# A change to a kernel

A Trainium2 kernel in raw Bass. Each change is traced through the code before it is run; then its result is given, and at the end why.

## The inputs

From the reference program:

~~~python
D_MODEL = 1024
BATCH = 1
SEQ = 512
DEPTH = 1
RWKV_HEADS = 8
RWKV_HEAD_DIM = 64
RWKV_DIM = RWKV_HEADS * RWKV_HEAD_DIM
RWKV_W_LORA = 64
RWKV_A_LORA = 64
RWKV_G_LORA = 128
RWKV_GN_EPS = 64e-5
MLA_HEADS = 8
MLA_Q_LORA = 256
MLA_KV_LORA = 128
MLA_NOPE_DIM = 64
MLA_ROPE_DIM = 32
MLA_V_DIM = 64
MLA_DIM = MLA_HEADS * MLA_V_DIM
ROPE_BASE = 10000.0
DIFF_HEADS = 4
DIFF_QK_DIM = 64
DIFF_V_DIM = 2 * DIFF_QK_DIM
DIFF_DIM = DIFF_HEADS * DIFF_V_DIM
REL_BUCKETS = 32
REL_MAX_DISTANCE = 128
D_FF = 2816
CONV_WIDTH = 3
N_BRANCHES = 3
Q_BLOCK = 128
NORM_EPS = 1e-6
RWKV_COLS = 3 * RWKV_DIM + RWKV_W_LORA + RWKV_A_LORA + RWKV_G_LORA
MLA_COLS = MLA_Q_LORA + MLA_KV_LORA + MLA_ROPE_DIM
DIFF_COLS = 2 * (DIFF_HEADS * 2 * DIFF_QK_DIM) + DIFF_DIM
GATE_COLS = N_BRANCHES * D_MODEL
IN_COLS = RWKV_COLS + MLA_COLS + DIFF_COLS + GATE_COLS
IN_SPLITS = (RWKV_COLS, RWKV_COLS + MLA_COLS, RWKV_COLS + MLA_COLS + DIFF_COLS)
DEPTH_2 = 2
HEAD_DIM = 64
NSA_HEADS = 8
def setup_inputs(seed=0):
    out = dict(first_inputs(seed))
    for name, value in second_inputs(seed + 1).items():
        if name != "x":
            out[name + "_2"] = value
    return out
def setup_inputs(seed=0):
    import zlib
    import numpy as np
    out = dict(_drawn_inputs(seed))
    spreads = {}
    factors = {'b_gate': 2.701,
     'rwkv_w2': 42.75,
     'rwkv_a0': 5.14,
     'rwkv_k_k': 21.028,
     'rwkv_k_a': 3.632,
     'rwkv_ln_w': 15.892,
     'rwkv_ln_b': 42.897,
     'mla_q_norm': 8.0,
     'mla_kv_norm': 8.0,
     'diff_subln': 12.096,
     'ffn_conv_b': 12.802,
     'cmp_pe_2': 8.0,
     'gm_ln_g_2': 4.086,
     'gm_ln_b_2': 4.77,
     'gm_bs_2': 3.224,
     'norm_ffn': 5.568}
    for name, (base, spread) in spreads.items():
        noise = np.random.default_rng([zlib.crc32(name.encode()), seed]).standard_normal(out[name].shape)
        drawn = base * np.exp(spread * noise) if base else spread * noise
        out[name] = jnp.asarray(drawn.astype(out[name].dtype))
    for name, factor in factors.items():
        out[name] = (out[name] * factor).astype(out[name].dtype)
    return out
~~~

## The kernel

This version passes the check below. Parts that the changes do not touch are left out, as marked.

~~~python
import itertools
import math
from contextlib import ExitStack
import numpy as np
import concourse.bass as bass
from concourse import mybir
F32 = mybir.dt.float32
F32R = mybir.dt.float32r
BF16 = mybir.dt.bfloat16
I32 = mybir.dt.int32
ALU = mybir.AluOpType
ACT = mybir.ActivationFunctionType
AX = mybir.AxisListType.X
MUL, ADD, SUB, MAX = ALU.mult, ALU.add, ALU.subtract, ALU.max
T = 512
D = 1024
# ... lines 17 to 70 left out
    at, off = 0, {}
# ... lines 72 to 86 left out
AHEAD = (2, 3, 6, 7)
# ... lines 88 to 96 left out
        self.at = {}
# ... lines 98 to 121 left out
        self.points.at[point] = (self.engine_sem, self.points.value[self.engine_sem])
    def wait_ge(self, *point):
        if self.points.known is not None:
            self.reached(*self.points.known[point])
    def own(self):
        self.reached(self.engine_sem, self.points.value[self.engine_sem])
# ... lines 128 to 131 left out
def fe(cols, name, idx, kt, rows=None):
    return [(name, idx, c128(k * 128) if rows is None else rows[k * 128:(k + 1) * 128], cols) for k in range(kt)]
def finish(steps):
    for _ in steps:
        pass
def chained(*gens):
    for g in gens:
        yield from g
        yield
def weave(main, side, pace=(1,)):
    for _, n in zip(main, itertools.cycle(pace)):
        for _ in range(n):
            next(side, None)
        yield
    for _ in side:
        yield
# ... lines 148 to 155 left out
def pipeline(n, stages, offsets):
    for step in range(n + max(offsets)):
        for f, o in zip(stages, offsets):
            if 0 <= step - o < n:
                f(step - o)
        yield
# ... lines 162 to 172 left out
class Memory:
    def __init__(self, nc, ctx, tag):
        self.nc = nc
        self.at = 16512
# ... lines 177 to 187 left out
        self.X = self.tiles("X", 8)
        self.HH, self.HL = self.tiles("HH", 8, F32R), self.tiles("HL", 8, F32R)
        self.nrm_at = self.at
        self.nrm = self.tiles("nrm", 6)
# ... lines 192 to 204 left out
        self.rkv, self.rs, self.S, self.U = [], [], [], []
        for i in range(2):
            self.rkv.append([(t if i and n != "rr" else r)(f"{n}{i}", 512) for n in ("rr", "rk", "rv")])
            self.rs.append({n: r(f"{n}{i}", 512) for n in RWKV})
            self.rs[i].update({n: self.rs[i][of] for n, of in ALSO.items()})
            self.S.append(r(f"S{i}", 64))
# ... lines 211 to 224 stand in the diff
        self.MH, self.ML = self.tiles("MH", 3, F32R, self.nrm_at), self.tiles("ML", 3, F32R, self.nrm_at + 3 * t4)
        assert r.at[0] <= top - 4 * 1280 * 4
        r = self.room(self.base + 12 * t4)
# ... lines 228 to 236 left out
        lo, hi = self.room(self.base), self.room(self.base + 8 * t4)
# ... lines 238 to 261 left out
        self.cP, self.gates = [c[:, 128 * g:128 * g + 128] for g in range(2)], c[:, 256:352]
# ... lines 263 to 269 left out
        self.tmp = [t[:, part(h)] for t in self.nrm[3:6] for h in range(2)]
        self.ps = [ctx.enter_context(nc.psum_tensor(f"ps{i}_{tag}", [128, T], F32))[:, :] for i in range(8)]
    def sb(self, name, cols, dt=F32, at=None):
        off = self.at if at is None else at
        size = cols * (2 if dt == BF16 else 4)
        if at is None:
            self.at += (size + 63) // 64 * 64
        return self.nc.alloc_sbuf_tensor_at(name, [128, cols], dt, offset=off).ap()
# ... lines 278 to 286 left out
        take.at = end
# ... lines 288 to 295 left out
    def C(self, name, a=0, b=None):
        at, n = self.koff[name]
        return self.kc[:, at + a:at + (n if b is None else b)]
    def V(self, name, i):
        at, n = self.voff[name]
        assert i < n
        return self.vec[:, at + i:at + i + 1]
    def Vs_(self, name):
        at, n = self.voff[name]
# ... lines 305 to 307 left out
        self.at = 0
    def pad(self):
        self.at = (self.at + 7) // 8 * 8
def drawn(gen, side, n):
    for _ in gen:
        for _ in range(n):
            next(side, None)
    for _ in range(n):
        next(side, None)
def part(h):
    return slice(256 * h, 256 * h + 256)
# ... lines 319 to 324 left out
class Pe:
# ... lines 326 to 329 left out
        self.turn, self.holds = {}, {}
    def bank(self, key, ring):
        i = self.turn[ring] = self.turn.get(ring, -1) + 1
        return self.claim(key, ring[i % len(ring)])
    def claim(self, key, b):
        if b in self.holds:
            self.w.wait_ge("free", self.holds[b])
        self.holds[b] = key
        self.banks[key] = b
        return self.m.ps[b]
    def mm(self, out, lhsT, rhs, start, stop, *points):
        i = self.e.matmul(out, lhsT, rhs, start=start, stop=stop, skip_group_check=True)
        if points:
            i.then_inc(*self.w.done(*points))
    def weights(self, spec):
# ... lines 345 to 349 left out
        cols = slice(j * 128, j * 128 + 128)
# ... lines 351 to 357 left out
    def linear(self, key, specs, hi, lo, ready, ring):
        out = self.bank(key, ring)
        n = len(specs)
        for i, s in enumerate(specs):
            wh, wl, used = self.weights(s)
            if ready:
                self.w.wait_ge(*ready[i])
            self.mm(out, wh, hi[i], i == 0, False)
            self.mm(out, wh, lo[i], False, False)
            end = [key] if i == n - 1 else []
            self.mm(out, wl, hi[i], False, i == n - 1, *end, *used)
            if i % 2 and not end:
                yield
    def three_linear(self, keys, specs, hi, lo, norm, ring):
        at = (self.turn.get(ring, -1) + 1) % len(ring)
        order = sorted(ring[at:] + ring[:at], key=lambda b: b == self.late)[:3]
        self.turn[ring] = ring.index(order[2])
# ... lines 375 to 416 left out
    def wide(self, key, specs, hi, lo, ready, ring, n=512):
        out = [self.bank(key + (tb,), ring) for tb in range(4)]
        for i, (name, idx, rows, cols) in enumerate(specs):
# ... lines 420 to 434 left out
    def sums(self, key, i, n, sq, ring=(7,)):
        if i == 0:
            self.sum_bank = self.bank(("sums", key), ring)
        self.w.wait_ge("sq", key, i)
        self.mm(self.sum_bank, self.m.C("ones"), sq[i % 2], i == 0, i == n - 1, ("sums", key, i), *([("sums", key)] if i == n - 1 else []))
# ... lines 440 to 485 left out
    def early(self):
        m = self.m
        base = 1792
        cols = [c128(base + i * 128) for i in range(3)] + [np.tile(np.arange(base + 384, base + 416), 4)]
        keys = [("cq", i) for i in range(3)] + [("kr",)]
        for key, c in zip(keys + [("dqk", i) for i in range(4)], cols + [c128(base + 416 + i * 128) for i in range(4)]):
# ... lines 492 to 506 left out
    def rwkv_front(self, st, q, fill):
# ... lines 508 to 510 left out
        ring, yb = ((2, 3), (4,)) if st == 0 else ((5, 6), (7,))
# ... lines 512 to 545 left out
        def side():
# ... lines 547 to 559 left out
            w.wait_ge(q, "scaled")
# ... lines 561 to 565 left out
        def inverse():
            for n in (2, 4, 8, 16, 32):
                b = self.bank((q, "NX", n), ring)
                w.wait_ge(q, "NTm", n)
                w.wait_ge(q, "X", n)
# ... lines 571 to 593 left out
    def rwkv_scan(self, st, q):
        m, w, s, S, U = self.m, self.w, self.m.rs[st], self.m.S[st], self.m.U[st]
        rr = m.rkv[st][0]
        ring, yb = ((2, 3), (4,)) if st == 0 else ((5, 6), (7,))
        y = self.bank((q, "Y"), yb)
        w.wait_ge(q, "W1T out")
        both = [pairs_of(p) for p in range(2)]
# ... lines 601 to 621 left out
    def rwkv_end(self, st, q):
        m, w, s = self.m, self.w, self.m.rs[st]
        ring, yb = ((2, 3), (4,)) if st == 0 else ((5, 6), (7,))
# ... lines 625 to 638 left out
    def rel_bias(self):
        m, w = self.m, self.w
        yield
# ... lines 642 to 647 stand in the diff
            cols = slice(128 * s, 128 * s + 128)
            self.mm(out[:, 0:n], m.Rh[:, cols], m.msk[g % 4][:, 0:n], s == 0, False)
            self.mm(out[:, 0:n], m.Rl[:, cols], m.msk[g % 4][:, 0:n], False, s == 7, ("mask used", g), *([("bias", g // 8)] if s == 7 else []))
# ... lines 651 to 656 left out
    def turned(self, b, P, nk, point, rows=128):
        for kt in range(nk):
            t = self.e.transpose(b[0:rows, kt * 128:(kt + 1) * 128], P[:, kt * 128:kt * 128 + rows], self.m.C("ident"))
            if kt == nk - 1:
                t.then_inc(*self.w.done(point))
    def rope(self, key, perm, x, n, ring):
        b = self.bank(("rope", key), ring)
        self.w.wait_ge("rope x", key)
        self.mm(b[:, 0:n], self.m.C(perm), x[:, 0:n], True, True, ("rope", key))
    def diff(self):
        m, w = self.m, self.w
        base = 1792 + 416
        dense = (0, 1, 2, 3)
# ... lines 670 to 676 left out
        def scores(n):
            h, i = divmod(n, 4)
            banks = [self.bank(("dS", n, mp), dense) for mp in range(2)]
            for mp in range(2):
                r = pairs_of(mp)
                self.causal(banks[mp], i, m.dq[h][r, :], m.dk[h][r, :])
            for mp in range(2):
                self.masked(banks[mp], i, ("dS", n, mp))
        def turn(n):
            b = self.bank(("dT", n), (4, 5))
            w.wait_ge("dP", n)
# ... lines 688 to 718 stand in the diff
        qr = [("lo", "q", i) for i in range(2)]
        for t2 in range(2):
            cols = np.concatenate([np.arange(h * 96 + 64, h * 96 + 96) for h in range(4 * t2, 4 * t2 + 4)])
            finish(self.linear(("qr", t2), fe(cols, "mla_w_uq", (0,), 2), m.MH, m.ML, qr, dense))
        for t4 in range(4):
            cols = np.concatenate([np.arange(h * 96, h * 96 + 64) for h in (2 * t4, 2 * t4 + 1)])
# ... lines 725 to 727 left out
        for t4 in range(4):
            cols = np.concatenate([np.arange(h * 128, h * 128 + 64) for h in (2 * t4, 2 * t4 + 1)])
# ... lines 730 to 735 left out
        def scores(k):
# ... lines 737 to 746 left out
        def turn(n):
# ... lines 748 to 750 left out
        def values(k):
# ... lines 752 to 756 left out
            for kt in range(i + 1):
                for p in range(2):
                    n = 2 * k + p
# ... lines 760 to 766 stand in the diff
                next(ahead, None)
        finish(ahead)
    def first_gate(self, k):
# ... lines 770 to 776 stand in the diff
        branches = list(enumerate(("w_branch_rwkv", "w_branch_mla", "w_branch_diff")))
        def branch(br, i):
            hs = slice(4 * br, 4 * br + 4)
            finish(self.linear(("br", br, i), fe(c128(i * 128), branches[br][1], (0,), 4), m.AH[hs], m.AL[hs], [("lo", "o", 4 * br + j) for j in range(4)], dense))
            if br == 0 and i % 2:
                h = i // 2
                b = self.bank(("dsum", h), (4, 5))
# ... lines 784 to 790 stand in the diff
        m = self.m
        hi, lo = m.merged(key)
# ... lines 793 to 798 left out
    def ffn(self, key, after, up, down):
        m = self.m
        dense = (0, 1, 2, 3, 4)
# ... lines 802 to 821 left out
    def mixer(self, l):
        m, w = self.m, self.w
        key = ("mixer", l)
        nm = ("mix_w_in_2", (l,))
        dense, wide, turns = (0, 1, 2), (4, 5, 6, 7), (3,)
        def turn(name):
            self.rope((key, name), "perm64", m.nrm[0], 512, turns)
        def lin(name, cols, before=None):
# ... lines 830 to 837 left out
        for k, _ in enumerate(self.wide((key, "gv"), vw, m.HH, m.HL, None, wide)):
            if k in (0, 2, 4):
                turn(("q", k // 2))
        kv = 512
# ... lines 842 to 856 left out
        self.e.transpose(b[:, 0:128], m.ch[:, 0:128], m.C("ident")).then_inc(*w.done((key, "cT")))
# ... lines 858 to 863 left out
        cols = np.concatenate([c128(kv + 3 * 128), c128(kv + 5 * 128), np.arange(1280, 1304), np.full(232, -1)])
# ... lines 865 to 870 left out
        for _ in range(2):
# ... lines 872 to 876 left out
        for what, br, i in BEHIND:
# ... lines 878 to 880 left out
    def nsa(self, l):
        m, w = self.m, self.w
        key = ("mixer", l)
        def scores(k):
            j, i, part = nsa_step(k)
# ... lines 886 to 899 left out
        def turn(k):
            j, i, part = nsa_step(k)
# ... lines 902 to 910 left out
        def values(k):
            j, i, part = nsa_step(k)
# ... lines 913 to 928 left out
    def gated(self, l):
        m, w = self.m, self.w
        key = ("mixer", l)
# ... lines 932 to 946 left out
        for what, br, i in BESIDE:
# ... lines 948 to 953 left out
    def gate(self, l, br, i, ring):
        m = self.m
        cols = c128(1304 + 1024 + br * 1024 + i * 128)
# ... lines 957 to 960 left out
        key = ("mixer", l)
# ... lines 962 to 1009 left out
    if br and i in AHEAD:
# ... lines 1011 to 1016 left out
class Act:
# ... lines 1018 to 1021 left out
    def ps(self, *key):
        return self.m.ps[self.banks[key if len(key) > 1 or isinstance(key[0], str) else key[0]]]
    def act(self, out, src, fn, *points, **kw):
        self.e.activation(out, src, fn, **kw).then_inc(*self.w.done(*points))
# ... lines 1026 to 1032 left out
    def spend(self, blocks):
        for i in range(blocks):
            n, j = divmod(self.cur.at, 8)
            if j == 0:
                self.split(n + NWS - 1)
            self.cur.at += 1
            if i % 2 and i < blocks - 1:
                yield
    def table(self):
        self.e.preload_act_table_set("natural_log_exp_and_others")
    def square(self, key, i, x, sq):
        if i >= 2:
            self.w.wait_ge("sums", key, i - 2)
        self.act(sq[i % 2], x, ACT.Square, ("sq", key, i))
    def square_kept(self, key, i):
        if i >= 2:
            self.w.wait_ge("sq taken", key, i - 2)
# ... lines 1050 to 1053 left out
        self.act(rs, rs, ACT.Exp, inverse, scale=-0.5)
    def root(self, key, rs, dim=D):
        self.w.wait_ge("sums", key)
        self.inverse_root(rs, self.ps("sums", key), dim, 1e-6, ("inverse std", key), ("free", ("sums", key)))
    def high(self, key, n, tmp, hi, shift=None):
        for i in range(n):
            self.w.wait_ge("scaled", key, i)
            if shift is None:
                self.act(hi[i], tmp[i % len(tmp)], ACT.Copy, ("hi", key, i))
            else:
                self.act(hi[i], tmp[i % len(tmp)], ACT.Identity, ("hi", key, i), bias=shift(i))
    def square_half(self, key, h):
        m, w = self.m, self.w
        if h == 0:
            w.wait_ge("sq taken", key, 5)
        w.wait_ge("x", key, 7, h)
        self.act(m.nrm[1][:, part(h)], m.X[7][:, part(h)], ACT.Square, ("sq", key, 7, h))
        if key == "fin":
            if h == 0:
                w.wait_ge("sq taken", "s00", 5)
            w.own()
            self.act(m.nrm[4][:, part(h)], m.nrm[1][:, part(h)], ACT.Copy, ("sq", "s00", 7, h), scale=m.nf2[:, 7:8])
    def root_half(self, key, h):
# ... lines 1077 to 1079 left out
        for k, rs, eps in roots:
            w.wait_ge("sums", k, h)
            self.act(rs[:, part(h)], self.ps("sums", k)[:, part(h)], ACT.Ln, *([("free", ("sums", k))] if h else []), scale=1.0 / D, bias=m.eps(eps))
        w.own()
        for k, rs, eps in roots:
            self.act(rs[:, part(h)], rs[:, part(h)], ACT.Exp, ("inverse std", k, h), scale=-0.5)
    def high_halves(self, key, shift=None):
        m, w = self.m, self.w
        group = sums_for(key)
        tmp, hi = m.tmp_of(key), halves(m.HH)
        w.wait_ge("inputs free", group)
        for n in range(16):
# ... lines 1092 to 1096 left out
            w.wait_ge("scaled", key, n)
# ... lines 1098 to 1107 left out
    def first_norm(self):
# ... lines 1109 to 1116 left out
        for i in range(8):
            self.w.wait_ge("scaled", "mix", i)
# ... lines 1119 to 1124 left out
    def copy(self, out, key, scale=1.0, n=512, free=True):
        self.w.wait_ge(*key)
        if free:
            self.act(out, self.ps(key)[:, 0:n], ACT.Copy, ("free", key), ("copied", key), scale=scale)
        else:
            self.act(out, self.ps(key)[:, 0:n], ACT.Copy, ("copied", key), scale=scale)
# ... lines 1131 to 1139 left out
            self.act(m.raw[0][:, 1:513], self.ps("rwkv wg", i), ACT.Copy, ("free", ("rwkv wg", i)), ("raw", "wg", i))
# ... lines 1141 to 1148 left out
        for i, key in enumerate(keys + [("dqk", i) for i in range(4)]):
# ... lines 1150 to 1179 left out
        self.act(dst, self.ps((q, name)), ACT.Copy, ("free", (q, name)), (q, name + " out"))
    def rwkv_front(self, st, q, fill):
# ... lines 1182 to 1232 left out
        def inverse():
# ... lines 1234 to 1261 left out
    def rel_bias(self):
        m, w = self.m, self.w
        yield
# ... lines 1265 to 1270 stand in the diff
                w.wait_ge("bias", g // 8)
                w.wait_ge("bias tables")
                b = self.ps("bias", g // 8)
# ... lines 1274 to 1277 left out
    def rope_x(self, key, src, x, n=512, scale=1.0):
        self.w.wait_ge(*src)
        self.act(x[:, 0:n], self.ps(src)[:, 0:n], ACT.Copy, ("free", src), ("rope x", key), scale=scale)
    def diff(self):
# ... lines 1282 to 1287 stand in the diff
            if i >= 2:
                for _ in range(32):
# ... lines 1290 to 1307 left out
        def exps(n):
            nk = (n % 4 + 1) * 128
            for mp in range(2):
                j = 2 * (n % 4) + mp
                w.wait_ge("dmax", n, mp)
                self.act(m.dP[j][:, 0:nk], m.dP[j][:, 0:nk], ACT.Exp, ("dexp", n, mp), scale=-1.0, bias=m.dst[j][:, 0:1], accum_out=m.dst[j][:, 1:2])
        def turn(n):
            nk = (n % 4 + 1) * 128
            w.wait_ge("dT", n)
# ... lines 1317 to 1348 stand in the diff
        w.wait_ge("pe diff")
        scale = 96 ** -0.5
        for t2 in range(2):
            finish(self.spend(2))
        for t4 in range(4):
            finish(self.spend(2))
            if t4 in (0, 2):
                t2 = t4 // 2
                w.wait_ge("kr turned") if t2 == 0 else w.wait_ge("qr turned", t2 - 1)
# ... lines 1358 to 1369 left out
        def exps(n):
# ... lines 1371 to 1376 left out
        def turn(n):
# ... lines 1378 to 1383 left out
        def values(n):
            if n % 8 == 7:
                w.wait_ge("mO", n)
                self.act(m.o[8 + n // 8], self.ps("mO", n // 8), ACT.Copy, ("free", ("mO", n // 8)), *([("mla out",)] if n == 31 else []))
        for step, _ in enumerate(pipeline(16, (both(exps), both(turn), both(values)), (1, 3, 4))):
            if step == 14:
# ... lines 1390 to 1395 stand in the diff
        finish(self.spend(8))
        w.wait_ge("dve mla")
# ... lines 1398 to 1401 left out
        for br in range(3):
            for i in range(8):
# ... lines 1404 to 1417 stand in the diff
                    for j in range(4, 8):
                        self.half(("o", j), order[j], m.AH[j])
# ... lines 1420 to 1427 left out
        w.wait_ge("gated", 23)
# ... lines 1429 to 1480 left out
    def square_weighted(self, i):
        m, w = self.m, self.w
        w.wait_ge("final scales")
        if i >= 2:
            w.wait_ge("sq taken", "s00", i - 2)
# ... lines 1486 to 1489 left out
    def swiglu(self, key, after, l, sub):
# ... lines 1491 to 1494 left out
        for half in range(2):
            for j in range(HID):
# ... lines 1497 to 1501 left out
                w.wait_ge(key, "gate", g)
                if g >= 3:
                    w.wait_ge("lo", key, "f", g - 3)
                self.act(y, self.ps(key, "gate", g), ACT.Silu, ("free", (key, "gate", g)), (key, "silu", g))
# ... lines 1506 to 1509 left out
    def mixer(self, l):
        m, w = self.m, self.w
        key = ("mixer", l)
# ... lines 1513 to 1516 left out
        def rope_x(k):
            if k:
                w.wait_ge("turned", (key, ropes[k - 1]))
# ... lines 1520 to 1554 left out
        for _ in range(3):
# ... lines 1556 to 1564 left out
        for what, br, i in BEHIND:
# ... lines 1566 to 1568 left out
    def nsa(self, l):
        m, w = self.m, self.w
        key = ("mixer", l)
        def exps(k):
            j, i, part = nsa_step(k)
# ... lines 1574 to 1584 left out
                self.act(m.nP[n % 6][:, 0:nk], self.ps(key, "S", k, g)[:, 0:nk], ACT.Exp, ("free", (key, "S", k, g)), (key, "exp", k, g), bias=st[:, 0:1], accum_out=st[:, 1:2])
        def turn(k):
            j, i, part = nsa_step(k)
# ... lines 1588 to 1599 left out
        def values(k):
# ... lines 1601 to 1605 left out
    def gated(self, l):
        m, w = self.m, self.w
        key = ("mixer", l)
# ... lines 1609 to 1614 left out
        for _ in range(4):
            yield
        halves = self.gated_halves(l)
        for n, (what, br, i) in enumerate(BESIDE):
# ... lines 1619 to 1622 left out
        key = ("mixer", l)
# ... lines 1624 to 1631 left out
        key = ("mixer", l)
# ... lines 1633 to 1641 left out
        key = ("mixer", l)
# ... lines 1643 to 1658 left out
    def gate(self, l, br, i):
        m, w = self.m, self.w
        key = ("mixer", l)
        yield from self.spend(8)
        w.wait_ge(key, "gate", br, i)
        if (br, i) in GATE_AFTER:
            w.wait_ge(key, "gated", *GATE_AFTER[br, i])
        elif not br:
            w.wait_ge(key, "y", 3)
        self.act(gate_tile(m, br, i), self.ps(key, "gate", br, i), ACT.Tanh, ("free", (key, "gate", br, i)), (key, "gate open", br, i), scale=0.5)
# ... lines 1669 to 1674 left out
    def merged(self, l, i):
        m = self.m
        self.w.wait_ge(("mixer", l), "gated", 0, i)
# ... lines 1678 to 1704 left out
class Dve:
# ... lines 1706 to 1709 left out
    def ps(self, *key):
        return self.m.ps[self.banks[key if len(key) > 1 or isinstance(key[0], str) else key[0]]]
    def tt(self, out, a, b, op, *points):
        self.e.tensor_tensor(out, a, b, op).then_inc(*self.w.done(*points))
    def ts(self, out, a, s1, s2, *ops_points):
        n = 1 if s2 is None else 2
        self.e.tensor_scalar(out, a, s1, s2, *ops_points[:n]).then_inc(*self.w.done(*ops_points[n:]))
    def stt(self, out, a, s, b, op1, op2, *points):
        self.e.scalar_tensor_tensor(out, a, s, b, op1, op2).then_inc(*self.w.done(*points))
# ... lines 1719 to 1725 left out
    def spend(self, blocks):
        for i in range(blocks):
            n, j = divmod(self.cur.at, 8)
            if j == 0:
                self.split(n + NWS - 1)
            self.cur.at += 1
            if i % 2 and i < blocks - 1:
                yield
    def root(self, key):
        self.w.wait_ge("inverse std", key)
    def square_added(self, key, i, at=0):
# ... lines 1737 to 1742 left out
    def scaled(self, key, src, gain, rs, tmp, hi, lo, shift=None, beside=None):
        n = len(src)
        for i in range(n + 1):
            if i < n:
                if i >= len(tmp):
                    self.w.wait_ge("hi", key, i - len(tmp))
                    self.w.wait_ge("lo", key, i - len(tmp))
                self.stt(tmp[i % len(tmp)], src[i], gain(i), rs, MUL, MUL, ("scaled", key, i))
            if i:
                s = tmp[(i - 1) % len(tmp)]
                self.w.wait_ge("hi", key, i - 1)
                if shift is None:
                    self.tt(lo[i - 1], s, hi[i - 1].bitcast(F32), SUB, ("lo", key, i - 1))
                else:
                    self.stt(lo[i - 1], s, shift(i - 1), hi[i - 1].bitcast(F32), ADD, SUB, ("lo", key, i - 1))
            if i == 2 and beside is not None:
                beside()
    def scaled_halves(self, key, gain, shift=None):
        m, w = self.m, self.w
        tmp = m.tmp_of(key)
        hi, lo, x, rs = halves(m.HH), halves(m.HL), halves(m.X), halves([m.nrm[2]])
        w.wait_ge("inputs free", sums_for(key))
        for n in range(18):
            if n == 3:
                self.late_half()
            if n < 16:
                if n % 8 == 0:
                    w.wait_ge("inverse std", key, n // 8)
                if n >= len(tmp):
                    w.wait_ge("hi", key, n - len(tmp))
                    w.wait_ge("lo", key, n - len(tmp))
# ... lines 1774 to 1788 left out
            into(7, self.ps(*key, h)[:, part(h)], part(h), ("free", key + (h,)), ("x", after, 7, h))
        take(0)
        self.late_half = lambda: take(1)
    def rest(self, point, src, hi, lo, *points):
        self.w.wait_ge("hi", *point)
        self.tt(lo, src, hi.bitcast(F32), SUB, ("lo",) + point, *points)
# ... lines 1795 to 1822 left out
    def modulation(self, l):
        m, w = self.m, self.w
        w.wait_ge("condition open", l)
# ... lines 1826 to 1875 left out
    def bank(self, q, *name):
        self.w.wait_ge(q, *name)
        return self.ps((q,) + name)
    def masked(self, q, name, dst, mask):
        self.tt(v3(dst), v3(self.bank(q, name)), bc(self.m.C(mask)), MUL, ("free", (q, name)), (q, name + " masked"))
    def rwkv_front(self, st, q, fill):
        m, w, s, S = self.m, self.w, self.m.rs[st], self.m.S[st]
        rr, rk, rv = m.rkv[st]
        C, V = m.C, m.V
# ... lines 1885 to 1892 left out
        for h in range(T // RESET):
            hs = slice(RESET * h, RESET * h + RESET)
            self.e.tensor_tensor_scan(s["L"][:, hs], C("reset"), s["ld"][:, hs], 0.0, MUL, ADD).then_inc(*w.done())
# ... lines 1896 to 1913 left out
        w.wait_ge(q, "exps")
# ... lines 1915 to 1946 left out
        def inverse():
# ... lines 1948 to 1960 left out
        m, w, s, S, U = self.m, self.w, self.m.rs[st], self.m.S[st], self.m.U[st]
# ... lines 1962 to 1971 left out
    def rwkv_end(self, st, q):
        m, w, s = self.m, self.w, self.m.rs[st]
        V = m.V
# ... lines 1975 to 1978 left out
        w.wait_ge(q, "y std")
# ... lines 1980 to 1988 left out
    def rel_bias(self):
        m, w = self.m, self.w
        sel = m.C("sel").rearrange("p (s q) -> p s q", s=8)
        for R, part in ((m.Rh, m.rl[:, 4:8]), (m.Rl, m.rl[:, 8:12])):
            for h in range(4):
                out = R.rearrange("p (s h q) -> p s h q", s=8, h=4)[:, :, h, :]
                self.ts(out, sel, part[:, h:h + 1], None, MUL, *([("bias tables",)] if h == 3 and R is m.Rl else []))
        w.wait_ge("positions")
        self.e.tensor_copy(m.rp, m.rp.bitcast(I32)).then_inc(*w.done())
# ... lines 1998 to 2008 stand in the diff
        self.tt(x[:, 0:n], x[:, 0:n], cos[:, 0:n], MUL)
        self.w.own()
        if out is not None:
            self.tt(out[:, 0:n], x[:, 0:n], tmp[:, 0:n], ADD, ("turned", key), *points)
    def diff(self):
# ... lines 2014 to 2026 left out
        for _ in range(4):
# ... lines 2028 to 2034 left out
        w.wait_ge("bias", 15)
        for h in (2, 3):
            self.e.tensor_copy(m.bias[h][96:128, off[3]:off[3] + 512], self.ps("bias", 15)[32 * h:32 * h + 32, :]).then_inc(*w.done())
        w.stamp("bias done")
        self.cur.pad()
        w.wait_ge("bias out")
        def exps(n):
            h, i = divmod(n, 4)
            nk = (i + 1) * 128
            for mp in range(2):
                P = m.dP[2 * (n % 4) + mp][:, 0:nk]
                w.wait_ge("dS", n, mp)
                if n >= 4 and mp == 0:
                    w.wait_ge("dT", n - 4)
                self.e.tensor_tensor_reduce(P, self.ps("dS", n, mp)[:, 0:nk], m.bias[h][:, off[i]:off[i] + nk], -1.0, -3 * NEG, ADD, ALU.min,
                                            m.dst[2 * (n % 4) + mp][:, 0:1]).then_inc(*w.done(("free", ("dS", n, mp)), ("dmax", n, mp)))
        def factors(n):
# ... lines 2052 to 2057 left out
            self.recip(m.dst[j + 1][:, 2:3], m.dst[j + 1][:, 1:2])
            w.own()
            self.ts(m.dst[j + 1][:, 3:4], m.dst[j + 1][:, 2:3], m.lam[:, 0:1], None, MUL)
# ... lines 2061 to 2067 stand in the diff
        pi2 = [6.28125, 0.0019350051879882812, 3.0198e-07]
        pi2[2] = 2 * math.pi - pi2[0] - pi2[1]
        w.own()
        self.ts(ang, m.rp, m.C("invf"), None, MUL)
        yield
        for name, out, shift in (("sin", m.sinT, 0.0), ("cos", m.cosT, math.pi / 2)):
# ... lines 2074 to 2084 left out
            if shift:
                w.own()
                self.ts(out, out, shift, None, ADD)
# ... lines 2088 to 2119 stand in the diff
        w.wait_ge("pe diff")
        for t2 in range(2):
            finish(self.spend(2))
# ... lines 2123 to 2136 left out
        def exps(n):
# ... lines 2138 to 2140 left out
        def factors(n):
# ... lines 2142 to 2147 left out
        for step, _ in enumerate(pipeline(16, (both(factors), both(exps)), (2, 1))):
            if step == 14:
                finish(self.spend(8))
    def merge_first(self, fill):
# ... lines 2152 to 2155 left out
        w.wait_ge("pe mla")
        for j in range(4):
            self.rest(("o", j), order[j], m.AH[j], m.AL[j])
# ... lines 2159 to 2166 stand in the diff
                if 2 <= k <= 5:
                    self.rest(("o", 2 + k), order[2 + k], m.AH[2 + k], m.AL[2 + k])
                w.wait_ge("br", br, i)
                w.wait_ge("gate open", k)
                if br == 0:
                    self.tt(m.mg[i], g, self.ps("br", br, i), MUL, ("free", ("br", br, i)), ("gated", k))
                else:
                    self.tt(g, g, self.ps("br", br, i), MUL, ("free", ("br", br, i)))
# ... lines 2175 to 2180 left out
                if br == 0 and i % 2:
                    h = i // 2
                    x, rs = order[8 + h], m.nrm[2]
# ... lines 2184 to 2192 left out
    def back(self, key, into, fill=iter(())):
        m, w = self.m, self.w
        for i in range(8):
# ... lines 2196 to 2204 left out
            if key == "ffn":
                w.wait_ge("x again")
# ... lines 2207 to 2260 left out
    def final_norm(self):
        m = self.m
        self.w.wait_ge("inverse std", "fin", 1)
# ... lines 2264 to 2291 left out
    def mixer(self, l):
        m, w = self.m, self.w
        key = ("mixer", l)
        self.adanorm(f"m{l}", l, 1)
        w.wait_ge("pe ffn end", f"s{l}0")
        w.wait_ge(key, "rope tables")
        names = [("q", i) for i in range(4)] + ["ks", "kw"]
        outs = m.qT + [m.ks, m.kw]
        def turned(k):
            self.turned((key, names[k]), 512, m.nrm[0], m.nrm[1], m.cos2, m.sin2, outs[k])
# ... lines 2302 to 2331 left out
        for _ in range(2):
# ... lines 2333 to 2336 left out
        for what, br, i in BEHIND:
# ... lines 2338 to 2348 left out
        self.stt(x, x, 1.0, self.ps(bank), ADD, MUL, ("free", bank))
    def nsa(self, l):
        m, w = self.m, self.w
        key = ("mixer", l)
# ... lines 2353 to 2355 left out
        def exps(k):
            j, i, part = nsa_step(k)
            for g in range(2):
                b = self.ps(key, "S", k, g)
# ... lines 2360 to 2369 left out
                    b3 = self.ps(key, "S", k, g)[:, 0:128].rearrange("p (i n) -> p i n", i=4)[:, :, 0:31]
                    self.tt(cP3[g], b3, per_query(m.cst[g][0]), ADD, ("free", (key, "S", k, g)), (key, "max", k, g))
        def factors(k):
            j, i, part = nsa_step(k)
# ... lines 2374 to 2396 left out
            for g in range(2):
                n, at = nsa_item(k, g), 4 * (3 * (j + 4 * g) + part) + i
                P = m.nP[n % 6][:, 0:nk]
                self.ts(P, P, m.nst[n % 6][:, 2:3], m.gates[:, at:at + 1], MUL, MUL, (key, "P", k, g))
        def values(k):
# ... lines 2402 to 2405 left out
    def gated(self, l):
        m, w = self.m, self.w
        key = ("mixer", l)
        yield
        yield
        ahead = itertools.chain.from_iterable(self.gate(l, 1, i) for i in AHEAD)
# ... lines 2412 to 2423 left out
        for n, (what, br, i) in enumerate(BESIDE):
# ... lines 2425 to 2433 left out
        key = ("mixer", l)
# ... lines 2435 to 2439 left out
    def gate_values(self, l):
        m, w = self.m, self.w
        key = ("mixer", l)
        sm, mn, va, rs = m.vst
# ... lines 2444 to 2462 left out
        w.wait_ge(key, "v std")
        self.recip(rs, rs)
    def layer_norm(self, l):
        m, w = self.m, self.w
        key = ("mixer", l)
        rs, vg = m.vst[3], m.ugate_v
        for _ in range(6):
# ... lines 2470 to 2483 left out
    def gate(self, l, br, i):
        yield from self.spend(8)
        yield
    def branch(self, l, br, i):
        m, w = self.m, self.w
        key, g = ("mixer", l), gate_tile(m, br, i)
        yield from self.spend(4)
        w.wait_ge(key, "br", br, i)
        w.wait_ge(key, "gate open", br, i)
        if br:
            self.stt(m.mg2[i], g, 1.0, self.ps(key, "br", br, i), ADD, MUL, ("free", (key, "br", br, i)), (key, "gated", br, i))
        else:
            self.stt(g, g, 1.0, self.ps(key, "br", br, i), ADD, MUL, ("free", (key, "br", br, i)))
# ... lines 2497 to 2504 left out
    def program(self):
# ... lines 2506 to 2531 left out
        for h in range(2):
            w.wait_ge("inverse std", "out", h)
# ... lines 2534 to 2538 left out
class Pool:
    def __init__(self, eng, points, m, dram):
        self.e, self.m, self.d, self.w = eng, m, dram, Side(points, eng, "pool_done")
    def load(self, dst, src, sem, *points):
        self.e.dma_start(dst, src).then_inc(*self.w.landed(sem, *points))
# ... lines 2544 to 2550 left out
    def decayed(self, st, q):
# ... lines 2552 to 2554 left out
        w.wait_ge(q, "exps")
# ... lines 2556 to 2560 left out
        key = ("mixer", l)
# ... lines 2562 to 2578 left out
    def program(self):
# ... lines 2580 to 2595 left out
        w.wait_ge("dve rwkv")
        w.wait_ge("pe rwkv")
        self.load(m.rp.bitcast(I32), d["pos"].partition_broadcast(128), "position_loads", ("positions",))
# ... lines 2599 to 2606 stand in the diff
        self.modulation(1)
        self.mixer(0)
        self.mixer(1)
class Sp:
    def __init__(self, eng, points, m, slabs, dram, wst):
        self.e, self.m, self.slabs, self.d, self.wst, self.w = eng, m, slabs, dram, wst, Side(points, eng, "sp_done")
    def program(self):
        m, w = self.m, self.w
        for i in range(8):
            self.e.dma_start(m.X[i], self.d["xT"][i]).then_inc(*w.landed(f"x_load{i}", ("x", i)))
# ... lines 2617 to 2620 left out
        for h in range(2):
            for i in range(8):
                w.wait_ge("y", h, i)
                self.e.dma_start(self.d["out"][i][:, part(h)], m.X[i][:, part(h)]).then_inc(*w.landed("out_store", ("out", h, i)))
# ... lines 2625 to 2651 left out
def pack_weights(specs, inputs):
    n = (len(specs) + 7) // 8
    out = np.zeros((n, 128, 8, 128), np.float32)
    for i, s in enumerate(specs):
        if s is None:
            continue
        name, idx, rows, cols = s
        w = inputs[name][idx]
        r0 = rows[0]
        src = w[r0:r0 + 128] if rows[-1] == r0 + 127 else w[rows]
# ... lines 2662 to 2680 left out
    before = np.concatenate([np.zeros((1, 4), np.float32), a["rel_bias"][:-1]])
# ... lines 2682 to 2706 left out
~~~

## The check

Each version is built for the chip and then run in the instruction-level simulator with its race detector on. The run must end, and the outputs must be finite and agree with the reference within bounds. A version can fail by a data race, a semaphore race, a deadlock, NaN or inf, wrong values, a read of memory that it has not written, or a refusal by the build. The simulator fills memory that was never written with NaN and refuses most reads of bytes that still belong to an earlier tile.

## Change 1, to the kernel above

~~~diff
--- before.py
+++ after.py
@@ -211,14 +211,14 @@
             self.U.append(r(f"U{i}", 64))
         assert r.at[0] <= top and t.at[0] <= self.nrm_at + 6 * t4, (r.at[0], top)
         self.bias = [self.sb(f"bias{h}", 1280, at=top - 4 * 1280 * 4 + h * 1280 * 4) for h in range(4)]
-        self.Rh, self.Rl = self.sb("Rh", 1024, F32R, self.nrm_at), self.sb("Rl", 1024, F32R, self.nrm_at + 4096)
         self.cq, self.ckv, self.kr, self.dq = self.X[0:2], self.X[2], self.X[3], self.X[4:8]
         r = self.room(self.base + 8 * t4)
         self.dk, self.dv = ([r(f"d{n}{i}", 512) for i in range(4)] for n in "kv")
+        p = r.at[0]
         self.dP, self.dPT = [r(f"dP{i}", 512) for i in range(8)], [r(f"dPT{i}", 512) for i in range(4)]
+        self.Rh, self.Rl = self.sb("Rh", 1024, F32R, p), self.sb("Rl", 1024, F32R, p + 4096)
+        self.msk = [self.sb(f"msk{i}", 512, F32R, p + 8192 + 2048 * i) for i in range(4)]
         self.dst = [r(f"dst{i}", 4) for i in range(8)]
-        self.msk = [self.sb(f"msk{i}", 512, F32R, self.nrm_at + 8192 + 2048 * i) for i in range(2)]
-        self.msk += [self.sb(f"msk{i}", 512, F32R, r.at[0] + 2048 * (i - 2)) for i in (2, 3)]
         self.prep = [r(f"prep{i}", 512) for i in range(2)]
         self.rp = r("rp", 512)
         self.sinT, self.cosT, self.mr, self.krT = (r(n, 512) for n in ("sinT", "cosT", "mr", "krT"))
@@ -642,6 +642,10 @@
         w.wait_ge("bias tables")
         for g in range(128):
             n, s = (g // 32 + 1) * 128, g % 8
+            if g == 60:
+                for i in range(2):
+                    self.sums("q", i, 2, m.dPT, (4, 5))
+                self.sums("kv", 0, 1, m.dPT[2:], (4, 5))
             if s == 0:
                 out = self.bank(("bias", g // 8), (6, 7))
             w.wait_ge("mask", g)
@@ -688,31 +692,23 @@
             self.turned(b, m.dP[2 * (n % 4)], n % 4 + 1, ("dT", n))
         def values(n):
             h, i = divmod(n, 4)
-            if i == 0:
-                self.do = self.bank(("dO", h), (6, 7))
+            if n == 0:
+                self.do = self.claim(("dO", 0), 6)
+            elif i % 2 == 0 and h:
+                w.wait_ge("dO taken", h - 1, i // 2)
             w.wait_ge("dv out")
             w.wait_ge("dPT", n)
             PT = m.dPT[n % 4]
             for kt in range(i + 1):
                 self.mm(self.do[:, i * 128:(i + 1) * 128], m.dv[kt][:, h * 128:h * 128 + 128], PT[:, kt * 128:(kt + 1) * 128],
                         kt == 0, kt == i, *([("dO", n)] if kt == i else []))
-        finish(weave(pipeline(16, (scores, turn, values), (0, 4, 5)), self.mla_prepared()))
-    def mla_prepared(self):
-        m = self.m
-        yield
-        yield
-        yield
-        for i in range(2):
-            self.sums("q", i, 2, m.prep, (0, 1, 2, 3))
-        yield
-        yield
-        yield
-        self.sums("kv", 0, 1, m.prep, (0, 1, 2, 3))
-        for _ in range(6):
-            yield
-        b = self.bank(("rope", "kr"), (0, 1, 2, 3))
-        self.mm(b, m.C("perm32"), m.kr, True, True, ("rope", "kr"))
-        yield
+        gates = chained(self.first_gate(0), self.first_gate(1), self.first_gate(2))
+        for step, _ in enumerate(pipeline(16, (scores, turn, values), (0, 4, 5))):
+            if step == 7:
+                b = self.bank(("rope", "kr"), dense)
+                self.mm(b, m.C("perm32"), m.kr, True, True, ("rope", "kr"))
+            if 1 <= step <= 16 and step % 4 != 3:
+                next(gates)
     def mla(self):
         m, w = self.m, self.w
         dense = (0, 1, 2, 3)
@@ -760,7 +756,7 @@
                     h = mla_item(n)[0]
                     self.mm(self.mo[pairs_of(p), i * 128:(i + 1) * 128], m.mv[kt][:, 64 * h:64 * h + 64], m.mPT[n % 4][:, kt * 128:(kt + 1) * 128],
                             kt == 0, kt == i, *([("mO", n)] if kt == i else []))
-        ahead = chained(self.first_gate(0), self.first_gate(1))
+        ahead = chained(self.first_gate(3), self.first_gate(4))
         for step, _ in enumerate(pipeline(16, (values, both(turn), scores), (4, 3, 0))):
             if step >= 15:
                 next(ahead, None)
@@ -770,7 +766,8 @@
         m = self.m
         br, i = divmod(k, 8)
         cols = c128(1792 + 416 + 1536 + br * 1024 + i * 128)
-        return self.linear(("gate", br, i), fe(cols, "w_in", (0,), 8), m.HH, m.HL, None, (0, 1, 2, 3) if k < 2 else (0, 1, 2, 3, 6, 7))
+        ring = (7,) if k < 3 else (0, 1, 2, 3) if k < 5 else (0, 1, 2, 3, 6, 7)
+        return self.linear(("gate", br, i), fe(cols, "w_in", (0,), 8), m.HH, m.HL, None, ring)
     def merge_first(self):
         m = self.m
         dense = (0, 1, 2, 3, 6, 7)
@@ -784,7 +781,9 @@
                 self.w.wait_ge("dsq", h)
                 self.mm(b, m.C("ones"), m.nrm[h % 2], True, True, ("dsum", h))
         for k in range(24):
-            if k + 2 < 24:
+            if k == 0:
+                finish(self.first_gate(5))
+            elif 4 <= k < 22:
                 finish(self.first_gate(k + 2))
             branch(*divmod(k, 8))
     def back(self, key, name, idx, dense):
@@ -1265,6 +1264,12 @@
         off = [0, 128, 384, 768]
         for g in range(128):
             yield
+            if g == 64:
+                self.root("q", m.dPT[3], 256)
+                self.root("kv", m.dPT[0], 128)
+            if g == 74:
+                self.high("q", 2, m.prep, m.MH)
+                self.high("kv", 1, m.dPT[1:], m.MH[2:])
             if g % 8 == 7:
                 i, j = divmod(g // 8, 4)
                 n = (i + 1) * 128
@@ -1282,6 +1287,9 @@
         m, w = self.m, self.w
         w.wait_ge("dve rwkv")
         w.wait_ge("pe rwkv")
+        for i in range(2):
+            self.square("q", i, m.cq[i], m.dPT)
+        self.square("kv", 0, m.ckv, m.dPT[2:])
         gb = self.rel_bias()
         for i, dst in enumerate(m.dk):
             finish(self.spend(8))
@@ -1317,32 +1325,22 @@
             if n >= 4:
                 w.wait_ge("dO", n - 4)
             self.act(m.dPT[n % 4][:, 0:nk], self.ps("dT", n)[:, 0:nk], ACT.Copy, ("free", ("dT", n)), ("dPT", n))
+        def gate_taken(n):
+            if n in (1, 6, 12):
+                k = (1, 6, 12).index(n)
+                w.wait_ge("gate", 0, k)
+                self.act(m.X[k], self.ps("gate", 0, k), ACT.Identity, ("free", ("gate", 0, k)), bias=m.V("b_gate", k))
         def values(n):
-            if n % 4 == 3:
+            h, i = divmod(n, 4)
+            if i % 2:
                 w.wait_ge("dO", n)
-                self.act(m.o[4 + n // 4], self.ps("dO", n // 4), ACT.Copy, ("free", ("dO", n // 4)))
-        finish(weave(pipeline(16, (exps, turn, values), (1, 4, 5)), self.mla_prepared()))
-    def mla_prepared(self):
-        m, w = self.m, self.w
+                cols = part(i // 2)
+                self.act(m.o[4 + h][:, cols], self.ps("dO", 0)[:, cols], ACT.Copy, ("dO taken", h, i // 2), *([("free", ("dO", 0))] if n == 15 else []))
         w.wait_ge("bias done")
-        for i in range(2):
-            self.square("q", i, m.cq[i], m.prep)
-        yield
-        yield
-        yield
-        self.root("q", m.mr, 256)
-        yield
-        self.high("q", 2, m.prep, m.MH)
-        yield
-        w.wait_ge("lo", "q", 1)
-        self.square("kv", 0, m.ckv, m.prep)
-        yield
-        yield
-        self.root("kv", m.mr, 128)
-        yield
-        self.high("kv", 1, m.prep, m.MH[2:])
-        yield
-        yield
+        w.wait_ge("lo", "kv", 0)
+        for step, _ in enumerate(pipeline(16, (exps, turn, gate_taken, values), (1, 4, 5, 5))):
+            if step in (2, 6, 12):
+                finish(self.spend(8))
     def mla(self):
         m, w = self.m, self.w
         w.wait_ge("dve diff")
@@ -1390,6 +1388,13 @@
                 finish(self.spend(8))
     def half(self, point, src, hi):
         self.act(hi, src, ACT.Copy, ("hi",) + point)
+    def first_gate(self, k):
+        m, w = self.m, self.w
+        gate = ("gate",) + divmod(k, 8)
+        w.wait_ge(*gate)
+        if k >= 6:
+            w.wait_ge("gated", k - 3)
+        self.act(m.nrm[3 + k % 3], self.ps(*gate), ACT.Sigmoid, ("free", gate), ("gate open", k), bias=m.V("b_gate", k))
     def merge_first(self):
         m, w = self.m, self.w
         order = m.o[0:4] + m.o[8:12] + m.o[4:8]
@@ -1404,14 +1409,16 @@
                 k = 8 * br + i
                 if k == 9:
                     self.modulation(0)
-                w.wait_ge("gate", br, i)
-                if k >= 3:
-                    w.wait_ge("gated", k - 3)
-                self.act(m.nrm[3 + k % 3], self.ps("gate", br, i), ACT.Sigmoid, ("free", ("gate", br, i)), ("gate open", k), bias=m.V("b_gate", k))
+                if k < 3:
+                    self.act(m.X[k], m.X[k], ACT.Sigmoid, ("gate open", k))
+                for ahead in {0: (3, 4), 1: (5,)}.get(k, ()):
+                    self.first_gate(ahead)
+                if k >= 6:
+                    self.first_gate(k)
                 if br == 2 and i:
                     w.wait_ge("gated", k - 1)
                     self.half(("mg", "ffn", i - 1), m.mg[i - 1], m.AH[i - 1])
-                if k + 2 < 24:
+                if k == 0 or 4 <= k < 22:
                     finish(self.spend(8))
                 finish(self.spend(4))
                 if k == 1:
@@ -1998,11 +2005,27 @@
         w.own()
         for g in range(128):
             n = (g // 32 + 1) * 128
+            if g == 72:
+                self.latents_scaled()
+            if g == 82:
+                self.latents_low()
             if g >= 4:
                 w.wait_ge("mask used", g - 4)
             self.ts(m.msk[g % 4][:, 0:n], m.rp[:, 0:n], m.rq[:, g:g + 1], None, ALU.is_le, ("mask", g))
             yield
         yield
+    def latents(self):
+        m = self.m
+        for key, n, src, gain, rs, tmp, at in (("q", 2, m.cq, "q_norm", m.dPT[3], m.prep, 0), ("kv", 1, [m.ckv], "kv_norm", m.dPT[0], m.dPT[1:], 2)):
+            for i in range(n):
+                yield key, i, src[i], m.V(gain, i), rs, tmp[i], m.MH[at + i], m.ML[at + i]
+    def latents_scaled(self):
+        for key, i, x, gain, rs, tmp, hi, lo in self.latents():
+            self.w.wait_ge("inverse std", key)
+            self.stt(tmp, x, gain, rs, MUL, MUL, ("scaled", key, i))
+    def latents_low(self):
+        for key, i, x, gain, rs, tmp, hi, lo in self.latents():
+            self.rest((key, i), tmp, hi, lo)
     def turned(self, key, n, x, tmp, cos, sin, out, *points):
         self.w.wait_ge("rope", key)
         self.tt(tmp[:, 0:n], self.ps("rope", key)[:, 0:n], sin[:, 0:n], MUL, ("free", ("rope", key)))
@@ -2061,7 +2084,16 @@
             self.ts(P0, P0, m.dst[j][:, 2:3], None, MUL)
             w.own()
             self.stt(P0, P1, m.dst[j + 1][:, 3:4], P0, MUL, ADD, ("dP", n))
-        finish(weave(pipeline(16, (exps, factors), (1, 2)), self.mla_prepared()))
+        for step, _ in enumerate(pipeline(16, (exps, factors), (1, 2))):
+            if step in (3, 7, 13):
+                finish(self.spend(8))
+            if step == 5:
+                w.wait_ge("sin")
+                self.ts(m.sinT, m.sinT, m.C("sgn1"), None, MUL)
+            if step == 8:
+                w.wait_ge("cos")
+                w.own()
+                self.turned("kr", 512, m.kr, m.mr, m.cosT, m.sinT, m.krT, ("kr turned",))
     def angles(self):
         m, w = self.m, self.w
         ang, kf, ki = m.cosT, m.mr, m.krT.bitcast(I32)
@@ -2088,32 +2120,6 @@
             w.own()
             self.ts(out, out, math.pi, -math.pi, ALU.min, MAX, ("angle", name))
             yield
-    def mla_prepared(self):
-        m, w = self.m, self.w
-        yield
-        yield
-        yield
-        yield
-        self.root("q")
-        w.wait_ge("copied", ("cq", 1))
-        self.scaled("q", m.cq, lambda i: m.V("q_norm", i), m.mr, m.prep, m.MH, m.ML)
-        yield
-        yield
-        yield
-        yield
-        self.root("kv")
-        self.scaled("kv", [m.ckv], lambda i: m.V("kv_norm", i), m.mr, m.prep, m.MH[2:], m.ML[2:])
-        yield
-        yield
-        yield
-        w.wait_ge("sin")
-        self.ts(m.sinT, m.sinT, m.C("sgn1"), None, MUL)
-        yield
-        yield
-        w.wait_ge("cos")
-        w.own()
-        self.turned("kr", 512, m.kr, m.mr, m.cosT, m.sinT, m.krT, ("kr turned",))
-        yield
     def mla(self):
         m, w = self.m, self.w
         w.wait_ge("act diff")
@@ -2159,8 +2165,8 @@
         for br in range(3):
             for i in range(8):
                 k = 8 * br + i
-                g = m.nrm[3 + k % 3]
-                if k + 2 < 24:
+                g = m.X[k] if k < 3 else m.nrm[3 + k % 3]
+                if k == 0 or 4 <= k < 22:
                     finish(self.spend(8))
                 if k < 22:
                     finish(self.spend(4))
@@ -2599,8 +2605,11 @@
         w.wait_ge("act diff")
         w.wait_ge("dve diff")
         w.wait_ge("pe diff")
-        for i in range(8):
-            self.load(m.X[i], d["xT"][i], "x_again", *([("x again",)] if i == 7 else []))
+        for i in range(3, 8):
+            self.load(m.X[i], d["xT"][i], "x_again")
+        w.wait_ge("gated", 2)
+        for i in range(3):
+            self.load(m.X[i], d["xT"][i], "x_again", *([("x again",)] if i == 2 else []))
         w.wait_ge("lo", "o", 7)
         self.modulation(0)
         w.wait_ge("ada used", 0, 71)
~~~

### Trace

1. Hunks in order.
 - Memory: `Rh`, `Rl` and `msk` move onto `p = r.at[0]`, the start of `dP`.
 - PE `rel_bias`: at g=60, norm sums of q and kv from `dPT` in ring (4, 5).
 - PE `diff`: all `dO` in bank 6, gates 0-2 in bank 7, the kr rope at step 7. PE `mla_prepared` goes.
 - PE `mla`, `first_gate` and `merge_first`: gates 3, 4 and then 5-23 are issued there, with new rings for gates 0-4.
 - ACT `rel_bias`: roots at g=64, highs at g=74. ACT `diff`: squares first, `gate_taken`, half-bank `dO` copies, spends.
 - ACT `merge_first`: sigmoid in `X[0:3]`, then `first_gate`.
 - DVE: `latents_scaled` at g=72, `latents_low` at g=82, sin and kr inside the pipeline, `g` from `X[k]`.
 - Pool: `X[0:3]` is reloaded after `("gated", 2)`.

2. Overlay sizes. `dP` is 8 tiles × 2048 = 16384 bytes from p. `Rh` is [p, p+4096), `Rl` ends at p+8192, and four masks of 2048 end at p+16384. The overlay ends exactly where `dPT` begins, so `dPT` is separate. Does DVE `exps` overwrite tables still being read? It follows `w.wait_ge("bias", 15)`, and that point is on the last matmul reading `Rl` and `msk`. Closed. The waits before the DVE table writes are in lines left out (2014-2026).

3. Latent chain. ACT squares write `dPT[0]`, `dPT[1]` and `dPT[2]` after "dve rwkv" and "pe rwkv". PE at g=60 waits ("sq", ...). ACT at g=64 waits for the sums, writes `dPT[3]`, then `dPT[0]` after the kv sum, by when PE has read the q squares. DVE at g=72 waits "inverse std", writes `prep[0:2]` and `dPT[1]`; ACT at g=74 waits "scaled"; DVE at g=82 waits "hi" inside `rest`. Is there a cycle? ACT at g=71 needs bias 8, which needs mask 71, issued before DVE's g=72 stop. ACT's next bias wait is g=79, after its highs. No cycle. The removed wait on ("copied", ("cq", 1)) is covered, as the inverse std is a later ACT point that depends on that data.

4. Reuse of `dPT`. ACT `turn(0)` to `turn(3)` write `dPT[0..3]`. `w.wait_ge("lo", "kv", 0)` precedes the pipeline and is DVE's last latent instruction. Closed. `MH` and `ML` at `nrm_at` no longer share bytes with `Rh`, so writing them during `rel_bias` does not hit a live table.

5. Gates in bank 7. `linear` on 8 specs yields after i=1, 3, 5, and `chained` adds one yield, so 4 `next` calls per gate. The calls fall on steps 1, 2, 4, 5 | 6, 8, 9, 10 | 12, 13, 14, 16: twelve, three whole gates. ACT takes them at n+5 = 6, 11, 17, after PE steps 5, 10, 16. Gate 1's claim in PE step 6 waits for ACT step 6, whose `turn(2)` needs `dT(2)`, issued earlier in PE step 6. Gate 2's claim in step 12 waits for ACT step 11, needing PE step 11 only. No deadlock.

6. The first claim of bank 7. If ring (6, 7) was fresh, bias 15 sits in bank 7, and DVE copies its h=2, 3 with `then_inc(*w.done())`, no "free" point. Gate 0 starts at PE step 1, before `scores(2)` first waits on a DVE-freed bank. Formerly that bank was reused at n=4, behind DVE work. Whether the "free" of bias 15 covers DVE is in lines left out (1274-1277), so this remains a possible race only.

7. Single `dO` bank, values. PE `values(n)` runs in step n+5. For n=0 it claims 6; for even i with h>0 it waits ("dO taken", h-1, i//2). ACT at odd n copies `part(i // 2)`, 256 columns. For h=1: n=4 waits taken (0,0), given by ACT at n=1, step 6; n=6 waits taken (0,1), given at n=3, step 8, against PE step 11. Last: n=14 waits taken (2,1) from n=11. So columns are never overwritten before their copy, and no wait looks forward.

8. Same bank, other columns. What keeps PE out of bank 6 while ACT reads it? ACT in step 6 issues `exps(5)`, `turn(2)`, `gate_taken(1)`, then `values(1)`, which waits `dO(1)` and reads bank 6 columns 0-255 on 128 partitions. PE in step 7 issues `scores(7)`, `turn(3)`, the rope, and, because stages run before the step test, `values(2)` comes even before the rope. `values(2)` has i=2, h=0: no "dO taken" wait. Its waits are "dv out" and ("dPT", 2), and ("dPT", 2) is incremented by ACT `turn(2)`, ahead of the copy. `scores(7)` and `turn(3)` wait on DVE results (`dS` frees, `dP(3)`), which need ACT's `exps(3)`, ACT step 4. `exps(5)` on DVE likewise needs nothing past ACT `turn(2)`.

9. So PE's write to columns 256-383 of bank 6 and ACT's read of columns 0-255 of bank 6 have no order between them. The Trainium skill's PSUM page says TensorE writing and ScalarE reading one bank × quadrant at once raises `PSUM_COLLISION`, disjoint columns included, with no arbitration. The pattern recurs: n=3 (ACT step 8, columns 256-511) against PE `values(4)` in step 9, which waits only taken (0,0). The replaced code copied the whole bank once at n%4==3 while the next head used the other bank of (6, 7), so this exposure is new in this place.

10. `merge_first`. PE: gate 5 at k=0, gates 6-23 at k=4..21. ACT: 3 and 4 at k=0, 5 at k=1, 6 onwards at their own k behind ("gated", k-3). `nrm[3 + k % 3]` gives 3, 4, 5 for k=3, 4, 5, so no slot is doubled. DVE reads `X[k]` for k<3; Pool loads `X[0:3]` after ("gated", 2). The "x again" point is on the last of eight loads on one semaphore, so the total is a full count. Closed. Spend counts: three of 8 blocks in `diff` on both engines match three gates of 8 specs.

11. kr rope. PE step 7 claims dense bank 0, held by dS(6, 0), freed by DVE `exps(6)` in its step 7. DVE frees it at step 8, before `scores(9)` wants it. Closed.

12. Weighing. Order of data bytes holds throughout; values and waits agree. The strongest fault is steps 8-9: an unordered PE write and ACT read in PSUM bank 6, first possible at n=2. Step 6 adds a possible second race on bank 7, of the same kind and earlier. It depends on how strictly banks are checked, so some chance of passing remains. The forecast is a bank conflict.

Verdict before the run: it fails with a data race (chance of passing: 40 in 100).

### Result

The version failed with a data race.

~~~text
PsumBankConflict: PSUM bank conflict (core 0): PE WRITE(ps7_run) and the earlier DVE READ(ps7_run) both use PSUM bank 7, partitions 64-95, and nothing orders them: the earlier instruction is DVE instruction #494 and engine PE is only synchronized with DVE instructions through #493.
Prior Instruction I-23863 : DVE TensorCopy wait:S[pe_done]>=366 out=[dt.float32@bias2_132_set+123648:[[1280, 32], [1, 512]]] in=[dt.float32@ps7_run_set+32768:[[512, 32], [1, 512]]]  update:S[dve_done]++1
Current Instruction I-3701 :  PE Matmult wait:S[act_done]>=256 out=[dt.float32@ps7_run_set:[[512, 128], [1, 512]]] in=[dt.float32r@HH_62_set:[[4096, 128], [1, 512]], dt.float32r@wh0_70_set:[[1024, 128], [1, 128]]] start_tensor_calc=True stop_tensor_calc=False tile_size=(128, 128) tile_position=(0, 0) 
~~~

## Trying a fix

Step 6 found it: the bias 15 copy (h=2, partitions 64-95) is DVE #494, and gate 0's first PE matmul into ps7 holds only act_done>=256, which carries DVE through #493. "bias done" must come first. Steps 8-9 name the same slip on bank 6; it is mended too.

~~~diff
--- before.py
+++ after.py
@@ -695,6 +695,6 @@
             if n == 0:
                 self.do = self.claim(("dO", 0), 6)
-            elif i % 2 == 0 and h:
-                w.wait_ge("dO taken", h - 1, i // 2)
+            elif i % 2 == 0:
+                w.wait_ge("dO taken", *divmod((n - 1) // 2, 2))
             w.wait_ge("dv out")
             w.wait_ge("dPT", n)
@@ -708,4 +708,6 @@
                 b = self.bank(("rope", "kr"), dense)
                 self.mm(b, m.C("perm32"), m.kr, True, True, ("rope", "kr"))
+            if step == 1:
+                w.wait_ge("bias done")
             if 1 <= step <= 16 and step % 4 != 3:
                 next(gates)
~~~

Gate 0 now follows both DVE copies out of bank 7. Before each even n from 2, PE waits for the copy after n-1, so bank 6 is never written beside an ACT read; PE step n+5 waits on ACT step n+4, which needs PE only through step n+4, so no cycle appears. The older column waits are covered by the newer ones. What remains is a later fault in the merge or in left-out lines that this one hid. Chance of passing: 77 in 100.

The patched version passed the check.

The pass bears out that gate 0 had to be ordered behind DVE's copies out of bank 7, which the wait for "bias done" does. The patched version was not run on a chip. It cures the fault. The bank 6 waits were not tested alone, so they are not proven. They give up the overlap of PE's even `values(n)` with ACT's half-bank copy. The message gives the synchronization with DVE, but not that `act_done` "carries" it.

## Why change 1 failed

The deciding rule is in the message and on the Trainium skill's PSUM page: a TensorE write and a VectorE read of one bank × quadrant need an order between them. Before the change bank 7 went to `("dO", h)` in ring (6, 7), and its first matmul waited for `dPT`, hence for `dP` and `exps`, DVE work queued after the copies. A chip would be exposed too, if the two overlap.

The trace in hindsight. The verdict, a data race, was right, but its leading cause was not the reported one: step 12 ranked bank 6 "the strongest fault" and bank 7 second, though it called the latter "earlier". Its "Order of data bytes holds throughout" is false, and bank 7 is not "of the same kind" as bank 6: the gate matmul writes all 512 columns, the very bytes that the copy still reads. Step 6 holds the reported fault and left it open because the "free" of bias 15 stands in left-out lines; the message settles that this "free" did not cover the DVE copy.

Steps 8 and 9 were not reached by the failing run. By the printed waits their pair, PE `values(2)` against ACT's copy, is unordered, and the patched version orders it, so no run showed that fault. Step 7 does not say that the claim on bank 6 for n=0 is followed by a wait for `dPT`, but against DVE's copies, which read bank 7, bank 6 does not need it.

Step 11's bank number assumes that `scores(0)` starts at bank 0, which left-out lines decide. Its order does not depend on that: the ring turn is shared, so after `scores(7)` the rope takes the bank that dS(6, 0) held, `scores(8)` takes the next two, and `scores(9)` is the first to want the rope's bank again.

To carry over. When a new user is put on a PSUM bank, list every earlier access to that bank by another engine and check that each one in the same quadrants is ordered before the new user's first access. The "free" point of the new claim may do this, or another wait passed before that access, as `dPT` did before the change. A "free" point on one reader does not by itself cover the readers on other engines.
